# A change to a kernel

A Trainium2 kernel in raw Bass. Each change is traced through the code before it is run; then its result is given, and at the end why.

## The inputs

From the reference program:

~~~python
D_MODEL = 1024
BATCH = 1
SEQ = 1024
DEPTH = 1
GRID_W = 64
WIN_R = 8
WIN_C = 16
NA_HEADS = 8
NA_HEAD_DIM = D_MODEL // 16
NA_WIDTH = NA_HEADS * NA_HEAD_DIM
GLA_HEADS = 4
GLA_DK = D_MODEL // 16
GLA_DV = D_MODEL // 8
GLA_KEY_WIDTH = GLA_HEADS * GLA_DK
GLA_VAL_WIDTH = GLA_HEADS * GLA_DV
GLA_RANK = 16
GLA_TAU = 16.0
HGRN_HEADS = 4
HGRN_DK = 128
HGRN_DV = D_MODEL // 8
HGRN_KEY_WIDTH = HGRN_HEADS * HGRN_DK
HGRN_VAL_WIDTH = HGRN_HEADS * HGRN_DV
CHUNK = 16
N_BRANCHES = 3
PROJ_SIZES = (NA_WIDTH, NA_WIDTH, NA_WIDTH,
              GLA_KEY_WIDTH, GLA_KEY_WIDTH, GLA_VAL_WIDTH, GLA_VAL_WIDTH, 2 * GLA_RANK,
              HGRN_KEY_WIDTH, 2 * HGRN_KEY_WIDTH, HGRN_VAL_WIDTH, HGRN_VAL_WIDTH,
              N_BRANCHES * D_MODEL)
PROJ_WIDTH = sum(PROJ_SIZES)
FFN_HIDDEN = ((8 * D_MODEL // 3 + 255) // 256) * 256
N_MOD = 6
RMS_EPS = 1e-6
NEG_INF = -1e30
F_FLOOR = 1e-30
kernel_name = 'hybrid_na_gla_hgrn2_encoder'
_drawn_inputs = setup_inputs
def setup_inputs(seed: int = 0) -> dict:
    key = jax.random.key(seed)
    ks = jax.random.split(key, 24)
    nrm = lambda k, shape, scale: jax.random.normal(k, shape, jnp.float32) * scale
    return {
        'x': nrm(ks[0], (BATCH, SEQ, D_MODEL), 1.0),
        'c': nrm(ks[1], (BATCH, D_MODEL), 1.0),
        'w_ada': nrm(ks[2], (DEPTH, D_MODEL, N_MOD * D_MODEL), D_MODEL ** -0.5),
        'b_ada': nrm(ks[3], (DEPTH, N_MOD * D_MODEL), 0.02),
        'norm1_w': 1.0 + nrm(ks[4], (DEPTH, D_MODEL), 0.02),
        'w_in': nrm(ks[5], (DEPTH, D_MODEL, PROJ_WIDTH), D_MODEL ** -0.5),
        'na_rpb': nrm(ks[6], (DEPTH, NA_HEADS, 2 * WIN_R - 1, 2 * WIN_C - 1), 0.1),
        'gla_lr_up': nrm(ks[7], (DEPTH, 2, GLA_RANK, GLA_KEY_WIDTH), GLA_RANK ** -0.5),
        'gla_lr_bias': nrm(ks[8], (DEPTH, 2, GLA_KEY_WIDTH), 0.02),
        'gla_norm_w': 1.0 + nrm(ks[9], (DEPTH, GLA_DV), 0.02),
        'hgrn_lb_logits': nrm(ks[10], (DEPTH, 2 * HGRN_KEY_WIDTH), 1.0),
        'hgrn_norm_w': 1.0 + nrm(ks[11], (DEPTH, HGRN_DV), 0.02),
        'w_proj_na': nrm(ks[12], (DEPTH, NA_WIDTH, D_MODEL), NA_WIDTH ** -0.5),
        'w_proj_gla': nrm(ks[13], (DEPTH, GLA_VAL_WIDTH, D_MODEL), GLA_VAL_WIDTH ** -0.5),
        'w_proj_hgrn': nrm(ks[14], (DEPTH, HGRN_VAL_WIDTH, D_MODEL), HGRN_VAL_WIDTH ** -0.5),
        'w_out': nrm(ks[15], (DEPTH, D_MODEL, D_MODEL), D_MODEL ** -0.5),
        'norm2_w': 1.0 + nrm(ks[16], (DEPTH, D_MODEL), 0.02),
        'w_ffn_gate': nrm(ks[17], (DEPTH, D_MODEL, FFN_HIDDEN), D_MODEL ** -0.5),
        'w_ffn_up': nrm(ks[18], (DEPTH, D_MODEL, FFN_HIDDEN), D_MODEL ** -0.5),
        'w_ffn_down': nrm(ks[19], (DEPTH, FFN_HIDDEN, D_MODEL), FFN_HIDDEN ** -0.5),
        'final_norm_w': 1.0 + nrm(ks[20], (D_MODEL,), 0.02),
    }
def setup_inputs(seed=0):
    import zlib
    import numpy as np
    out = dict(_drawn_inputs(seed))
    spreads = {}
    factors = {'norm1_w': 4.489,
     'na_rpb': 79.175,
     'gla_lr_bias': 22.076,
     'gla_norm_w': 25.45,
     'hgrn_norm_w': 26.31,
     'norm2_w': 17.354,
     'final_norm_w': 24.605}
    for name, (base, spread) in spreads.items():
        noise = np.random.default_rng([zlib.crc32(name.encode()), seed]).standard_normal(out[name].shape)
        drawn = base * np.exp(spread * noise) if base else spread * noise
        out[name] = __import__('jax').numpy.asarray(drawn.astype(out[name].dtype))
    for name, factor in factors.items():
        out[name] = (out[name] * factor).astype(out[name].dtype)
    return out
~~~

## The kernel

This version passes the check below. Parts that the changes do not touch are left out, as marked.

~~~python
import concourse.bass as bass
from concourse import mybir
from contextlib import ExitStack
F32 = mybir.dt.float32
F32R = mybir.dt.float32r
U8 = mybir.dt.uint8
ACT = mybir.ActivationFunctionType
ALU = mybir.AluOpType
P = 128
D_MODEL = 1024
T = 1024
KD = 8
HALF = 512
NC = 8
LEVELS = [64, 32, 16, 8, 4, 2, 1]
NQ = 2 * len(LEVELS)
NADA = 16
EPS = 1e-6
F_FLOOR = 1e-30
LN_SPLIT = 2.0 ** -50
KF = 11
# ... lines 22 to 40 stand in the diff
    "diff_ready": (0, dict(hgrn_in=2, hgrn=NQ + 2, hgrn_last=NQ, gla=2 + NQ)),
    "exp_ready": (0, dict(hgrn=2 + NQ, gla=2 + NQ)),
    "ksum_ready": (0, dict(hgrn=1)),
    "kdec_ready": (0, dict(hgrn=2, gla=2)),
# ... lines 45 to 51 left out
    "acc_ready": (0, dict(out=2, dn1=2)),
    "sum_done": (0, dict(n2=1, fin=1)),
    "rstd_ready": (0, dict(pre=1, n2=1, fin=1)),
    "norm_ready": (0, dict(pre=8, n2=8, fin=8)),
# ... lines 56 to 78 stand in the diff
    "y_st1": (0, dict(out=1, dn0=1)),
    "out_st": (0, dict(fin=8)),
}
# ... lines 82 to 87 stand in the diff
    for name, (first, per) in PLAN.items():
        n, base[name] = first, {}
        for st in TRIPS:
            base[name][st] = n
            n += TRIPS[st] * per.get(st, 0)
    ctx = ExitStack()
    with ctx:
        sems = {k: ctx.enter_context(nc.semaphore(k)) for k in PLAN if k != "tile"}
        sem = lambda name: ctx.enter_context(nc.semaphore(name))
# ... lines 97 to 108 left out
        pool_step, dve_step = sem("pool_step"), sem("dve_step")
        lr_ld = sem("lr_ld")
        cmask_ld = sem("cmask_ld")
        class Pass:
            def __init__(self, e, stage, i=0):
                self.e, self.st, self.i, self.n = e, stage, i, {}
            def at(self, name, n):
                return base[name][self.st] + PLAN[name][1].get(self.st, 0) * self.i + n
            def up(self, name):
                self.n[name] = self.n.get(name, 0) + 1
                return sems[name]
            def wait(self, name, n):
                v = self.at(name, n)
                if isinstance(v, int) and v <= 0:
                    return
                self.e.wait_ge(sems[name], v)
            def wait_dma(self, name, n):
                v = self.at(name, n) * 16
                if isinstance(v, int) and v <= 0:
                    return
                self.e.wait_ge(sems[name], v)
            def tile(self, j):
                return self.at("tile", j)
            def tile_half(self, j):
                b, k = base["tile"][self.st], TILES[self.st]
                return b // 2 + (k // 2) * self.i + j // 2
            def wait_evac(self, j):
                self.e.wait_ge(tile_free[j % 2], self.tile_half(j) + 1)
            def wait_tile(self, j):
                self.e.wait_ge(tile_done, self.tile(j) + 1)
            def free_tile(self, ins, j):
                ins.then_inc(tile_free[j % 2], 1)
                self.wait_evac(j)
            def own(self, ins, name):
                ins.then_inc(self.up(name), 1)
                self.e.wait_ge(sems[name], self.at(name, self.n[name]))
            def free(self, ins, name, use):
                ins.then_inc(sems[name], 1)
                self.e.wait_ge(sems[name], self.at(name, use + 1))
            def end(self):
                for k, v in self.n.items():
                    TALLY[(k, self.st)] = v
# ... lines 151 to 154 left out
        def at(name, offset, shape, dt=F32):
# ... lines 156 to 162 left out
        WR = sb("WR", [P, 2, 2, KF, P], F32R)
        RAW = sb("RAW", [P, 2, KF, P])
        hs_at = place[0]
        HS = sb("HS", [P, 16, T], F32R)
# ... lines 167 to 169 left out
        BIG = at("BIG", z_at, [P, 24, T], F32R)
        px_at = z_at + 22 * T * 4
        PX = at("PX", px_at, [P, 2, NC, P + 1])
        CB = at("CB", px_at + 2 * NC * (P + 1) * 4, [P, T])
        LR = at("LR", px_at + (2 * NC * (P + 1) + T) * 4, [32, T])
        sb("rest_of_LR", [P, 16])
        PRM = sb("PRM", [P, NPRM])
        MOD = sb("MOD", [P, 48])
        SCL = sb("SCL", [P, 2, KD])
        MT = sb("MT", [P, 8])
# ... lines 180 to 182 left out
        CM = sb("CM", [P, 2, P])
        LUP = sb("LUP", [32, 2, P])
        AN = sb("AN", [P, 2, NC])
        SM = sb("SM", [P, 16])
        MASKF = at("MASKF", hs_at + 10 * T * 4, [P, len(LEVELS), P])
        ONES, IDENT = CM[:, 0, :], CM[:, 1, :]
        zt = lambda k: ZT[:, k, :]
        PD = [ctx.enter_context(nc.psum_tensor(f"PD{j}", [P, T], F32)) for j in range(2)]
        PG = ctx.enter_context(nc.psum_tensor("PG", [P, T], F32))
        PM = ctx.enter_context(nc.psum_tensor("PM", [P, T], F32))
        gates_dr = nc.dram_tensor("gates_scratch", [24, P, T], F32).ap()
        o_dr = nc.dram_tensor("o_scratch", [12, P, T], F32).ap()
        y_dr = nc.dram_tensor("y_scratch", [8, P, T], F32).ap()
        lr_dr = nc.dram_tensor("lr_scratch", [32, T], F32).ap()
        bias_dr = nc.dram_tensor("bias_scratch", [8, P, 14 * 64], F32).ap()
        Q, K0, K1, F0, F1, V, G = range(7)
        XB = [7, 8, 9, 10]
        A0, VT0, KT0, KT1, QD0, QD1, S0, S1, GB = 11, 12, 13, 14, 15, 16, 17, 18, 19
        LNX = KT1
        QRAW = KT0
        gV = [K1, V]
        gG = [G, 19]
# ... lines 205 to 208 left out
        def px_view(d, s):
            lo = 1 - d
            nb = P // (2 * s)
            v = PX[:, d, :, lo:lo + P].rearrange("p c (b t) -> p c b t", t=2 * s)
            r = PX[:, d, :, s:s + 2 * s * (nb - 1) + 1:2 * s] if nb > 1 else PX[:, d, :, s:s + 1]
            r = r.rearrange("p c (b o) -> p c b o", o=1).to_broadcast([P, NC, nb, 2 * s])
# ... lines 215 to 221 stand in the diff
        NTI = at("NTI", z_at + 9216 * 4, [P, 2, 5 * P])
        NCM = at("NCM", z_at + 10496 * 4, [P, 64 + 5 * P])
        def na_step(k):
            t = k % 8
            us = range(0, 4) if t < 2 else range(4, 8) if t > 5 else range(t - 2, t + 3)
            return k // 8, t, list(us)
# ... lines 228 to 230 left out
        def _(sp):
            sp.dma_start(PRM[:, :], prm).then_inc(const_ld, 16)
            sp.dma_start(CM[:, :, :], cmat).then_inc(const_ld, 16)
            sp.dma_start(MASKF[:, :, :], masks).then_inc(const_ld, 16)
            sp.dma_start(CB[:, :], cvec.to_broadcast([P, T])).then_inc(const_ld, 16)
            for k in range(4):
                sp.dma_start(ZT[:, 4 * k:4 * k + 4, :], w_ada[:, 4 * k:4 * k + 4, :]).then_inc(ada_pre[k], 16)
                if k == 0:
                    sp.dma_start(ZT[:, 16:24, :], xt).then_inc(x_ld, 16)
                    sp.dma_start(RAW[:, 1, 0:KD, :], w_lr).then_inc(w_raw[1], 16)
            def load(c, j, src):
# ... lines 242 to 259 stand in the diff
                    c = Pass(sp, st, i)
                    for j in range(per):
                        load(c, j, src[bass.ds(i * per + j, 1)])
        @block.gpsimd
        def _(pool):
            pool.sem_inc(w_raw[0], 16)
# ... lines 266 to 270 left out
            def split(slot, kt, n, half, inc):
                pool.wait_ge(w_raw[slot], 16 * (half + 1))
                if not (isinstance(n, int) and n - 1 <= 0):
                    pool.wait_ge(tile_done, n - 1)
                pool.sem_inc(pool_step, 1)
                raw, hi, lo = RAW[:, slot, 0:kt, :], WR[:, slot, 0, 0:kt, :], WR[:, slot, 1, 0:kt, :]
                pool.tensor_copy(hi, raw).then_inc(w_hi, inc)
# ... lines 278 to 284 stand in the diff
                    for j in range(2):
                        split(j, kt, i * 2 + (b + j), i + b // 2, 1)
        @block.tensor
        def _(pe):
            def dense(c, j, kt, mov, lo_at, each=None):
                pe.wait_ge(w_ready, c.tile(j) + 1)
                pe.wait_ge(tile_free[j % 2], c.tile_half(j))
                s = j % 2
                for k in range(kt):
                    if each is not None:
                        Pass(pe, each[0]).wait("lo_ready", each[1] + k + 1)
                    for n, (w, x) in enumerate(((0, 0), (0, lo_at), (1, 0))):
                        for h in range(2):
                            last = pe.matmul(PD[s][:, h * HALF:(h + 1) * HALF], WR[:, s, w, k, :],
                                             mov[:, k + x, h * HALF:(h + 1) * HALF],
                                             start=(k == 0 and n == 0), stop=(k == kt - 1 and n == 2))
                last.then_inc(tile_done, 1)
            def sum_squares(c, src):
                for ct in range(KD):
                    c.wait("sq_ready", ct + 1)
                    for h in range(2):
                        last = pe.matmul(PG[:, h * HALF:(h + 1) * HALF], ONES, src(ct)[:, h * HALF:(h + 1) * HALF],
                                         start=(ct == 0), stop=(ct == KD - 1))
                    last.then_inc(c.up("sq_used"), 1)
            def total(c, acc):
                for h in range(2):
                    last = pe.matmul(PG[:, h * HALF:(h + 1) * HALF], ONES, acc[:, h * HALF:(h + 1) * HALF],
                                     start=True, stop=True)
                last.then_inc(c.up("sum_done"), 1)
# ... lines 314 to 317 left out
            for k in range(KD):
                c.wait("lo_ready", k + 1)
                for n, (w, x) in enumerate(((0, 0), (0, KD), (1, 0))):
                    for h in range(2):
                        last = pe.matmul(PD[1][:, h * HALF:(h + 1) * HALF], WR[:, 1, w, k, :],
# ... lines 323 to 326 left out
            def turn(c, src, use):
                c.wait("misc_free", use)
                for n in range(NC):
                    last = pe.transpose(PM[:, n * P:(n + 1) * P], src[:, n * P:(n + 1) * P], IDENT)
                last.then_inc(c.up("misc_done"), 1)
# ... lines 332 to 350 left out
            def states(c, use, d, heads):
                c.wait("misc_free", use)
                KT = zt(KT0 + d)
# ... lines 354 to 358 left out
            def outputs(c, use, rows, vt, a):
                c.wait("misc_free", use)
                for n in range(NC):
# ... lines 362 to 367 left out
                    for m, (l, r) in enumerate(terms):
                        last = pe.matmul(PM[:, cols], l, r, start=(m == 0), stop=(m == len(terms) - 1))
                last.then_inc(c.up("misc_done"), 1)
            def head_sums(c, use, nth, sq):
                c.wait("osq_ready", nth + 1)
                for h in range(2):
                    c.wait(f"gram_free{h}", use)
                    pe.matmul(PG[:, h * HALF:(h + 1) * HALF], ONES, zt(sq)[:, h * HALF:(h + 1) * HALF],
                              start=True, stop=True).then_inc(c.up("gram_done"), 1)
# ... lines 377 to 381 left out
            def hgrn_head(c):
# ... lines 383 to 389 left out
                c.wait("misc_free", 3)
# ... lines 391 to 400 left out
                outputs(c, 5, ALL, VT0, A0)
                head_sums(c, 8, 0, A0)
                c.end()
            with pe.Fori(0, TRIPS["hgrn"]) as i:
# ... lines 405 to 412 stand in the diff
                    c.wait("misc_free", d)
                    for h in range(2):
# ... lines 415 to 426 stand in the diff
                c.wait("misc_free", 6)
                for d in range(2):
                    states(c, 6 + d, d, list(zip(ROWS, gVT)))
                    gram(c, d, zt(K0), zt(Q), ROWS[d])
                for l in range(len(LEVELS)):
# ... lines 432 to 483 stand in the diff
                for j in range(6):
                    dense(c, j, 4, BIG[:, 8 * (j % 3):8 * (j % 3) + 8, :], 4, ("mid", 4 * (j % 3)))
            with pe.Fori(0, TRIPS["out"]) as i:
                c = Pass(pe, "out", i)
# ... lines 488 to 507 left out
        def _(act):
            act.sem_inc(sems["gram_free0"], 1)
            act.sem_inc(sems["gram_free1"], 1)
            act.sem_inc(sems["misc_free"], 1)
            act.sem_inc(sems["mod_ready"], 1)
            for m in range(3):
                act.sem_inc(sems[f"gate_st{m}"], 16)
            act.sem_inc(sems["o_st"], 16)
            act.sem_inc(tile_free[0], 1)
# ... lines 517 to 534 left out
            for ct in range(KD):
                c.wait("norm_ready", ct + 1)
                c.own(A(HS[:, ct, :], zt(16 + ct), ACT.Identity, bias=MOD[:, ct:ct + 1], scale=SCL[:, 0, ct:ct + 1]), "hi_ready")
            act.wait_ge(tile_done, 2)
            c.own(A(zt(0)[0:32, :], PD[1][0:32, :], ACT.Copy), "act_own")
            act.sem_inc(tile_free[1], 1)
# ... lines 541 to 547 stand in the diff
            def decays(c, d):
                c.wait("diff_ready", EARLY[c.st] + d + 1)
                x, lo = zt(XB[d]), 1 - d
                dst = zt(QD0) if d == 0 else zt(F1)
# ... lines 552 to 554 left out
            def level_exp(c, q):
                s = LEVELS[q // 2]
                c.wait("diff_ready", EARLY[c.st] + 2 + q + 1)
# ... lines 558 to 560 left out
            def store_gate(c, j, m, row, gb):
                c.wait_tile(j)
                c.wait_dma(f"gate_st{m}", c.n.get(f"gate_st{m}", 0))
                c.free_tile(A(zt(gb), PD[j % 2][:, :], ACT.Sigmoid), j)
                act.dma_start(gates_dr[bass.ds(row, 1)].rearrange("n p t -> (n p) t"), zt(gb)
                              ).then_inc(c.up(f"gate_st{m}"), 16)
            def head_out(c, use, nth, ob, sq, rb, gu):
                c.wait("misc_done", use + 1)
# ... lines 569 to 572 left out
                act.sem_inc(sems["gram_free0"], 1)
                act.sem_inc(sems["gram_free1"], 1)
                c.own(A(zt(rb), zt(rb), ACT.Exp, scale=-0.5), "orstd_ready")
            def store_o(c, nth, row, ob):
                c.wait("o_ready", nth + 1)
                act.dma_start(o_dr[bass.ds(row, 1)].rearrange("n p t -> (n p) t"), zt(ob)).then_inc(c.up("o_st"), 16)
            def raw_tile(c, j, dst):
                c.wait_tile(j)
                c.free_tile(A(zt(dst), PD[j % 2][:, :], ACT.Copy), j)
# ... lines 582 to 603 left out
            def decay_tile(c, j, d):
# ... lines 605 to 607 left out
                act.sem_inc(c.up("f_ready"), 1)
# ... lines 609 to 612 left out
            def fill_head(c, j):
                if j < 4:
                    store_gate(c, j, j - 1, c.i * 3 + (j - 1), GB + j - 1)
                elif j < 6:
                    if j == 5:
                        decay_ln(c, 0)
                    c.wait_dma(f"gate_st{j - 4}", 1)
# ... lines 620 to 629 left out
            raw_tile(c, 3, V)
            c.end()
            with act.Fori(0, TRIPS["hgrn"]) as i:
                hgrn_head(Pass(act, "hgrn", i), i, fill_head)
# ... lines 634 to 652 stand in the diff
                    c.own(A(x, x, ACT.Exp, scale=-1.0), "act_own")
# ... lines 654 to 666 stand in the diff
                for hh in range(2):
                    for h in range(2):
                        c.wait("gram_done", 2 * hh + h + 1)
                        c.free(A(zt(gA[hh])[:, h * HALF:(h + 1) * HALF], PG[:, h * HALF:(h + 1) * HALF], ACT.Copy, scale=2.0),
# ... lines 671 to 719 stand in the diff
            for n in range(12):
                if n % 4 == 0:
                    act.wait_ge(o_ld[n // 4], 16)
                c.own(A(BIG[:, 8 * (n // 4) + n % 4, :], H2[:, n, :], ACT.Copy), "hi_ready")
            c.end()
            with act.Fori(0, TRIPS["merge"]) as i:
                c = Pass(act, "merge", i)
                for j in range(6):
                    act.wait_ge(tile_free[j % 2], c.tile_half(j))
                    act.dma_start(zt(24 + j % 2), gates_dr[bass.ds(i * 6 + j, 1)].rearrange("n p t -> (n p) t")
                                  ).then_inc(c.up(f"in_ld{j % 2}"), 16)
# ... lines 731 to 736 left out
            with act.Fori(0, TRIPS["out"]) as i:
                c = Pass(act, "out", i)
                for j in range(2):
                    act.wait_ge(tile_free[j], c.tile_half(j))
                    act.dma_start(zt(24 + j), xt[:, bass.ds(i * 2 + j, 1), :].rearrange("p n t -> p (n t)")
                                  ).then_inc(c.up(f"in_ld{j}"), 16)
                for j in range(2):
                    x1 = ZT[:, bass.ds(i * 2 + (16 + j), 1), :].rearrange("p n t -> p (n t)")
                    c.wait_evac(j)
                    act.dma_start(y_dr[bass.ds(i * 2 + j, 1)].rearrange("n p t -> (n p) t"), x1
                                  ).then_inc(c.up(f"y_st{j}"), 16)
# ... lines 748 to 801 left out
        def _(dve):
# ... lines 803 to 875 left out
            def carry(c, use, d):
                c.wait("misc_done", use + 1)
                S = chunked(zt(S0 + d))
                ps = chunked(PM[:, :])
                order = list(range(0, 7)) if d == 0 else list(range(7, 0, -1))
                for m, n in enumerate(order):
                    to = S[:, n + 1 if d == 0 else n - 1, :]
                    if m == 0:
                        ins = dve.tensor_copy(to, ps[:, n, :])
                    else:
                        ins = stt(to, S[:, n, :], AN[:, d, n:n + 1], ps[:, n, :], ALU.mult, ALU.add)
                    if m == len(order) - 1:
                        c.free(ins, "misc_free", use)
                    else:
                        c.own(ins, "dve_own")
# ... lines 891 to 907 left out
            def hgrn_head(c, i, last):
# ... lines 909 to 918 left out
                for q in range(NQ):
                    level_products(c, q, K0, K1)
                    if q == 0:
                        carry(c, 4, 1)
                        c.wait("gram_free0", 1)
                        c.wait("gram_free1", 1)
# ... lines 925 to 951 left out
            cumulate(c, 0)
            cumulate(c, 1)
            c.end()
# ... lines 955 to 962 stand in the diff
                    f, x = zt(F0 + d), zt(XB[d])
                    c.own(stt(x, f, -1.0, f, ALU.mult, ALU.max), "ln_in")
                for d in range(2):
                    c.wait("ln_out", d + 1)
                    f = zt(F0 + d)
# ... lines 968 to 987 stand in the diff
                        if q >= 2:
                            c.wait("gram_done", 4 * (q // 2 + 1))
# ... lines 990 to 1037 stand in the diff
                at = 8 * (n // 4) + n % 4
                c.wait("hi_ready", n + 1)
                c.own(tt(BIG[:, at + 4, :], H2[:, n, :], BIG[:, at, :].bitcast(F32), ALU.subtract), "lo_ready")
            c.end()
# ... lines 1042 to 1112 left out
def kernel(**inputs):
# ... lines 1114 to 1125 left out
    w_ada = a["w_ada"][0].T.reshape(48, P, D_MODEL).transpose(1, 0, 2)
    w = a["w_in"][0]
    w_lr = np.concatenate([w[:, 3072:3104], np.zeros((D_MODEL, P - 32), w.dtype)], axis=1)
    w_lr = pieces(w_lr)[0]
    order = []
    gate = [5664 + (2 - g % 3) * D_MODEL + (g // 3) * P for g in range(24)]
    head = [[3616 + P * h, 4128 + P * h, 3104 + P * h, 4640 + P * h] for h in range(4)]
# ... lines 1133 to 1143 stand in the diff
    w_out = pieces(a["w_out"][0])
    wg, wu, wd = pieces(a["w_ffn_gate"][0]), pieces(a["w_ffn_up"][0]), pieces(a["w_ffn_down"][0])
    w_up = np.stack([wg, wu], axis=1).reshape(2, 2 * KF, P, KD, P)
    w_dn = np.stack([wd[:, :, 0:KF], wd[:, :, KF:2 * KF]])
    lup = np.zeros((2, 32, 2, P), w.dtype)
# ... lines 1149 to 1180 left out
~~~

## The check

Each version is built for the chip and then run in the instruction-level simulator with its race detector on. The run must end, and the outputs must be finite and agree with the reference within bounds. A version can fail by a data race, a semaphore race, a deadlock, NaN or inf, wrong values, a read of memory that it has not written, or a refusal by the build. The simulator fills memory that was never written with NaN and refuses most reads of bytes that still belong to an earlier tile. The race detector takes semaphore waits and drains, with what follows from them, as order. Queue order serves between TensorE's matmuls and transposes, except in the row-tile case below; on another engine it does not order a compute instruction's write after an earlier compute instruction's read, whatever the distance. It also counts as data races, when nothing orders them, two engines on one PSUM bank and 32-partition quadrant, reads included; two matmuls from different row tiles of one tiling mode into one bank and quadrant; and two Pool instructions in which different Q7 cores both read or both write the same 16 partitions, the cores being counted from each operand's start partition. A wait on an engine's compute instruction covers its earlier compute instructions. Most reads of SBUF or PSUM bytes last written under another tensor's name are refused, padding included.

## Change 1, to the kernel above

~~~diff
--- before.py
+++ after.py
@@ -22,19 +22,20 @@
 NEG_INF = -1e30
 PC_C, PC_BADA, PC_N1, PC_N2, PC_NF, PC_GN, PC_HN, PC_LB, PC_ZB = 0, 8, 56, 64, 72, 80, 81, 82, 90
 NPRM = 94
-TRIPS = dict(pre=1, hgrn_in=1, hgrn=3, hgrn_last=1, gla=2, na=4, mid=1, merge=4, mid2=1, out=4, n2=1, up0=11, dn0=4, up1=11, dn1=4, fin=1)
-TILES = dict(pre=2, hgrn_in=4, hgrn=8, hgrn_last=8, gla=8, na=4, merge=6, out=2, up0=2, dn0=2, up1=2, dn1=2)
+TRIPS = dict(pre=1, hgrn_in=1, hgrn=3, hgrn_last=1, gla0=1, gla1=1, na=2, mid=1, merge=4, mid2=1, out=4, n2=1, up0=11, dn0=4, up1=11, dn1=4, fin=1)
+TILES = dict(pre=2, hgrn_in=4, hgrn=8, hgrn_last=8, gla0=10, gla1=10, na=6, merge=6, out=2, up0=2, dn0=2, up1=2, dn1=2)
 PLAN = {
     "tile": (0, TILES),
     "gram_done": (0, dict(hgrn=18, gla=36)),
-    "gram_free0": (1, dict(hgrn=9, gla=18, na=1)),
+    "gram_free0": (1, dict(hgrn=9, gla=18, na=2)),
     "gram_free1": (1, dict(hgrn=9, gla=18)),
-    "misc_done": (0, dict(hgrn=6, gla=10, na=1)),
-    "misc_free": (1, dict(hgrn=6, gla=10, na=1)),
-    "dve_own": (0, dict(pre=37, hgrn_in=26, hgrn=56, hgrn_last=30, gla=50, na=27, merge=2, mid2=1, n2=10)),
+    "misc_done": (0, dict(hgrn=6, gla=10, na=2)),
+    "misc_free": (1, dict(hgrn=6, gla=10, na=2)),
+    "dve_own": (0, dict(pre=37, hgrn_in=26, hgrn=56, hgrn_last=30, gla=50, na=54, merge=2, mid2=1, n2=10)),
     "act_own": (0, dict(pre=4, hgrn_in=4, hgrn=23, hgrn_last=19, gla=22, n2=1, fin=1)),
     "param_ready": (0, dict(pre=1)),
     "sig_ready": (0, dict(hgrn=2, gla=2)),
+    "qk_ready": (0, dict(gla1=2)),
     "f_ready": (0, dict(hgrn_in=2, hgrn=2, hgrn_last=0)),
     "ln_in": (0, dict(hgrn_in=2, hgrn=2, hgrn_last=0, gla=2)),
     "ln_out": (0, dict(hgrn_in=2, hgrn=2, hgrn_last=0, gla=2)),
@@ -56,23 +57,23 @@
     "hi_ready": (0, dict(pre=8, mid=12, mid2=8, n2=8, up0=1, up1=1)),
     "lo_ready": (0, dict(pre=8, mid=12, mid2=8, n2=8, up0=1, up1=1)),
     "merged": (0, dict(merge=2)),
-    "s_done": (0, dict(na=16)),
-    "s_read": (0, dict(na=16)),
-    "pv_done": (0, dict(na=1)),
-    "max_ready": (0, dict(na=16)),
-    "p_exp": (0, dict(na=16)),
-    "p_norm": (0, dict(na=16)),
-    "pt_done": (0, dict(na=16)),
-    "pt_ready": (0, dict(na=16)),
-    "ada_ld0": (0, dict(na=1)),
-    "ada_ld1": (0, dict(na=1)),
-    "mod_ready": (1, dict(na=1)),
+    "s_done": (0, dict(na=32)),
+    "s_read": (0, dict(na=32)),
+    "pv_done": (0, dict(na=2)),
+    "max_ready": (0, dict(na=32)),
+    "p_exp": (0, dict(na=32)),
+    "p_norm": (0, dict(na=32)),
+    "pt_done": (0, dict(na=32)),
+    "pt_ready": (0, dict(na=32)),
+    "ada_ld0": (0, dict(na=2)),
+    "ada_ld1": (0, dict(na=2)),
+    "mod_ready": (1, dict(na=2)),
     "lup_ld": (0, dict(gla=1)),
-    "bias_ld": (0, dict(na=1)),
-    "o_st": (1, dict(hgrn=1, gla=2, na=1)),
-    "gate_st0": (1, dict(hgrn=1, hgrn_last=3, gla=1, na=1)),
-    "gate_st1": (1, dict(hgrn=1, hgrn_last=2, gla=1)),
-    "gate_st2": (1, dict(hgrn=1, hgrn_last=2)),
+    "bias_ld": (0, dict(na=2)),
+    "o_st": (1, dict(hgrn=1, gla=2, na=2)),
+    "gate_st0": (1, dict(hgrn=1, hgrn_last=3, gla0=1, gla1=2)),
+    "gate_st1": (1, dict(hgrn=1, hgrn_last=2, gla0=1, gla1=2)),
+    "gate_st2": (1, dict(hgrn=1, hgrn_last=2, gla1=2)),
     "in_ld0": (0, dict(merge=3, out=1, dn0=1, dn1=1)),
     "in_ld1": (0, dict(merge=3, out=1, dn0=1, dn1=1)),
     "y_st0": (0, dict(out=1, dn0=1)),
@@ -82,6 +83,8 @@
 for _, per in PLAN.values():
     if "hgrn" in per:
         per.setdefault("hgrn_last", per["hgrn"])
+    if "gla" in per:
+        per["gla0"] = per["gla1"] = per.pop("gla")
 TALLY = {}
 def trunk(nc, cvec, prm, masks, cmat, cmask, xt, w_ada, w_lr, w_in, w_proj, w_out, w_up, w_dn, lup, rpb, out):
     base = {}
@@ -215,7 +218,7 @@
             return v, r
         def px_last(d):
             return PX[:, d, :, P:P + 1].to_broadcast([P, NC, P])
-        NQT, NK, NV, NVT, NGB, NW = 0, 1, 2, 3, 11, 14
+        NQT, NK, NV, NVT, NW = 0, 1, 2, 3, 14
         NS = at("NS", z_at + 4 * T * 4, [P, 3, 5 * P])
         NPT = at("NPT", z_at + 6 * T * 4, [P, 2, 5 * P])
         NTR = at("NTR", z_at + 7424 * 4, [P, 2, 14 * 64])
@@ -242,18 +245,18 @@
                 sp.wait_ge(w_ready, c.tile(j) - 1)
                 sp.dma_start(RAW[:, j % 2, 0:src.shape[2], :], src.rearrange("n p k m -> p (n k) m")
                              ).then_inc(w_raw[j % 2], 16)
-            for st in ("hgrn_in", "hgrn", "hgrn_last", "gla", "na"):
+            for st in ("hgrn_in", "hgrn", "hgrn_last", "gla0", "gla1", "na"):
                 per, first = TILES[st], base["tile"][st] - TILES["pre"]
                 with sp.Fori(0, TRIPS[st]) as i:
                     c = Pass(sp, st, i)
                     for j in range(per):
                         load(c, j, w_in[bass.ds(i * per + (first + j), 1)])
-                        if st == "na" and j == 3:
-                            c.wait("mod_ready", 0)
+                        if st == "na" and j % 3 == 2:
+                            c.wait("mod_ready", j // 3)
                             c.wait_evac(0)
                             for a in range(2):
                                 sp.dma_start(ZT[:, NW + 4 * a:NW + 4 * a + 4, :],
-                                             w_ada[:, bass.ds(i * 8 + (NADA + 4 * a), 4), :]).then_inc(sems[f"ada_ld{a}"], 16)
+                                             w_ada[:, bass.ds(i * 16 + (NADA + 8 * (j // 3) + 4 * a), 4), :]).then_inc(sems[f"ada_ld{a}"], 16)
             for st, src, per in (("merge", w_proj, 6), ("out", w_out, 2), ("up0", w_up[0], 2), ("dn0", w_dn[0], 2),
                                  ("up1", w_up[1], 2), ("dn1", w_dn[1], 2)):
                 with sp.Fori(0, TRIPS[st]) as i:
@@ -278,7 +281,7 @@
                 pool.wait_ge(w_hi, n + 1)
                 pool.tensor_tensor(lo, raw, hi.bitcast(F32), ALU.subtract).then_inc(w_ready, inc)
             split(1, KD, 1, 0, 2)
-            for st, kt in (("hgrn_in", 8), ("hgrn", 8), ("hgrn_last", 8), ("gla", 8), ("na", 8), ("merge", 4), ("out", 8), ("up0", 8), ("dn0", KF),
+            for st, kt in (("hgrn_in", 8), ("hgrn", 8), ("hgrn_last", 8), ("gla0", 8), ("gla1", 8), ("na", 8), ("merge", 4), ("out", 8), ("up0", 8), ("dn0", KF),
                            ("up1", 8), ("dn1", KF)):
                 with pool.Fori(0, TRIPS[st] * TILES[st] // 2) as i:
                     b = base["tile"][st]
@@ -405,8 +408,7 @@
                 hgrn_head(Pass(pe, "hgrn", i))
             hgrn_head(Pass(pe, "hgrn_last"))
             ROWS = [slice(0, 64), slice(64, 128)]
-            with pe.Fori(0, TRIPS["gla"]) as i:
-                c = Pass(pe, "gla", i)
+            def gla_pair(c, first, fills):
                 c.wait_dma("lup_ld", 1)
                 pe.wait_ge(lr_ld, 16)
                 for d in range(2):
@@ -415,12 +417,12 @@
                         last = pe.matmul(PM[:, h * HALF:(h + 1) * HALF], LUP[:, d, :], LR[:, h * HALF:(h + 1) * HALF],
                                          start=True, stop=True)
                     last.then_inc(c.up("misc_done"), 1)
-                for j in range(4):
+                for j in range(first + 2):
                     dense(c, j, KD, HS, KD)
                 for hh in range(2):
-                    c.wait_evac(2 + hh)
+                    c.wait_evac(first + hh)
                     turn(c, zt(gV[hh]), 2 + hh)
-                dense(c, 4, KD, HS, KD)
+                dense(c, first + 2, KD, HS, KD)
                 for d in range(2):
                     c.wait("kdec_ready", d + 1)
                     turn(c, zt(F0 + d), 4 + d)
@@ -432,52 +434,54 @@
                     c.wait("x_ready", 2 * l + 2)
                     for hh in range(2):
                         level(c, 2 + 2 * l + hh, l, ROWS[hh])
-                    if l in (1, 3, 5):
-                        dense(c, 5 + l // 2, KD, HS, KD)
+                    if l < fills:
+                        dense(c, first + 3 + l, KD, HS, KD)
                 for hh in range(2):
                     c.wait("attn_ready", hh + 1)
                     outputs(c, 8 + hh, ROWS[hh], gVT[hh], gA[hh])
                     head_sums(c, 16 + hh, hh, XB[2 + hh])
                 c.end()
+            gla_pair(Pass(pe, "gla0"), 2, 5)
+            gla_pair(Pass(pe, "gla1"), 0, 7)
             with pe.Fori(0, TRIPS["na"]) as i:
                 c = Pass(pe, "na", i)
-                for j in range(3):
-                    dense(c, j, KD, HS, KD)
-                c.wait_evac(2)
-                turn(c, zt(NV), 0)
-                dense(c, 3, KD, HS, KD)
-                c.wait("misc_free", 1)
-                c.wait_evac(2)
-                c.wait_evac(3)
-                c.wait("gram_free0", 0)
-                c.wait("gram_free1", 0)
-                for k in range(19):
-                    if k < 16:
-                        if k >= 2:
-                            c.wait("s_read", k - 1)
-                        head, t, us = na_step(k)
-                        rows, n = ROWS[head], len(us) * P
-                        for lo in range(0, n, HALF):
-                            hi = min(n, lo + HALF)
-                            last = pe.matmul(PD[k % 2][:, lo:hi], zt(NQT)[rows, t * P:(t + 1) * P],
-                                             zt(NK)[rows, us[0] * P + lo:us[0] * P + hi], start=True, stop=True)
-                        last.then_inc(c.up("s_done"), 1)
-                    if 2 <= k <= 17:
-                        c.wait("p_norm", k - 1)
+                for u in range(2):
+                    for j in range(3 * u, 3 * u + 3):
+                        dense(c, j, KD, HS, KD)
+                    c.wait_evac(3 * u + 2)
+                    turn(c, zt(NV), u)
+                    c.wait("misc_free", u + 1)
+                    c.wait_evac(3 * u + 1)
+                    c.wait("gram_free0", u)
+                    if u == 0:
+                        c.wait("gram_free1", 0)
+                    for k in range(19):
+                        if k < 16:
+                            if k >= 2:
+                                c.wait("s_read", 16 * u + k - 1)
+                            head, t, us = na_step(k)
+                            rows, n = ROWS[head], len(us) * P
+                            for lo in range(0, n, HALF):
+                                hi = min(n, lo + HALF)
+                                last = pe.matmul(PD[k % 2][:, lo:hi], zt(NQT)[rows, t * P:(t + 1) * P],
+                                                 zt(NK)[rows, us[0] * P + lo:us[0] * P + hi], start=True, stop=True)
+                            last.then_inc(c.up("s_done"), 1)
+                        if 2 <= k <= 17:
+                            c.wait("p_norm", 16 * u + k - 1)
+                            if k >= 3:
+                                c.wait("pt_ready", 16 * u + k - 2)
+                            for m in range(len(na_step(k - 2)[2])):
+                                last = pe.transpose(PM[:, m * P:(m + 1) * P], NS[:, (k - 2) % 3, m * P:(m + 1) * P], IDENT)
+                            last.then_inc(c.up("pt_done"), 1)
                         if k >= 3:
-                            c.wait("pt_ready", k - 2)
-                        for m in range(len(na_step(k - 2)[2])):
-                            last = pe.transpose(PM[:, m * P:(m + 1) * P], NS[:, (k - 2) % 3, m * P:(m + 1) * P], IDENT)
-                        last.then_inc(c.up("pt_done"), 1)
-                    if k >= 3:
-                        c.wait("pt_ready", k - 2)
-                        head, t, us = na_step(k - 3)
-                        rows = ROWS[head]
-                        for m, u in enumerate(us):
-                            last = pe.matmul(PG[rows, t * P:(t + 1) * P], zt(NVT)[:, u * P + rows.start:u * P + rows.stop],
-                                             NPT[:, (k - 3) % 2, m * P:(m + 1) * P],
-                                             start=(m == 0), stop=(m == len(us) - 1))
-                last.then_inc(c.up("pv_done"), 1)
+                            c.wait("pt_ready", 16 * u + k - 2)
+                            head, t, us = na_step(k - 3)
+                            rows = ROWS[head]
+                            for m, kt in enumerate(us):
+                                last = pe.matmul(PG[rows, t * P:(t + 1) * P], zt(NVT)[:, kt * P + rows.start:kt * P + rows.stop],
+                                                 NPT[:, (k - 3) % 2, m * P:(m + 1) * P],
+                                                 start=(m == 0), stop=(m == len(us) - 1))
+                    last.then_inc(c.up("pv_done"), 1)
                 c.end()
             with pe.Fori(0, TRIPS["merge"]) as i:
                 c = Pass(pe, "merge", i)
@@ -541,7 +545,7 @@
             act.dma_start(lr_dr, zt(0)[0:32, :]).then_inc(lr_st, 16)
             act.wait_ge(lr_st, 16)
             c.end()
-            EARLY = dict(hgrn=-2, hgrn_last=-2, gla=0)
+            EARLY = dict(hgrn=-2, hgrn_last=-2, gla0=0, gla1=0)
             def evac_turned(c, dst, use, nth):
                 c.wait("misc_done", nth)
                 c.free(A(dst, PM[:, :], ACT.Copy), "misc_free", use)
@@ -634,19 +638,21 @@
             hgrn_head(Pass(act, "hgrn_last"), 3, lambda c, j: store_gate(c, j, (j - 1) % 3, 9 + (j - 1), GB + (j - 1) % 3))
             act.dma_start(LR[:, :], lr_dr).then_inc(lr_ld, 16)
             for m in range(3):
-                Pass(act, "gla").wait_dma(f"gate_st{m}", 0)
-            Pass(act, "gla").wait_dma("o_st", 0)
-            with act.Fori(0, TRIPS["gla"]) as i:
-                c = Pass(act, "gla", i)
-                act.dma_start(LUP[:, :, :], lup[bass.ds(i, 1)].rearrange("n r d m -> (n r) d m")
+                Pass(act, "gla0").wait_dma(f"gate_st{m}", 0)
+            Pass(act, "gla0").wait_dma("o_st", 0)
+            def gla_pair(c, i, first, fill):
+                act.dma_start(LUP[:, :, :], lup[i]
                               ).then_inc(c.up("lup_ld"), 16)
                 for d in range(2):
                     c.wait("misc_done", d + 1)
-                    c.free(A(zt(F0 + d), PM[:, :], ACT.Identity, bias=PRM[:, bass.ds(i + (PC_ZB + 2 * d), 1)]), "misc_free", d)
-                c.wait_tile(0)
-                c.free_tile(A(zt(Q), PD[0][:, :], ACT.Copy, scale=0.125), 0)
-                c.wait_tile(1)
-                c.free_tile(A(zt(K0), PD[1][:, :], ACT.Copy), 1)
+                    c.free(A(zt(F0 + d), PM[:, :], ACT.Identity, bias=PRM[:, i + PC_ZB + 2 * d:i + PC_ZB + 2 * d + 1]), "misc_free", d)
+                if i == 0:
+                    c.wait_tile(0)
+                    c.free_tile(A(zt(Q), PD[0][:, :], ACT.Copy, scale=0.125), 0)
+                    raw_tile(c, 1, K0)
+                else:
+                    c.own(A(zt(Q), zt(QRAW), ACT.Copy, scale=0.125), "qk_ready")
+                    c.own(A(zt(K0), zt(V), ACT.Copy), "qk_ready")
                 for d in range(2):
                     c.wait("ln_in", d + 1)
                     x = zt(XB[d])
@@ -654,13 +660,12 @@
                     c.own(A(x, x, ACT.Ln, bias=EP[:, 1:2]), "ln_out")
                 for hh in range(2):
                     c.wait_dma(f"gate_st{hh}", 0)
-                    c.wait_tile(2 + hh)
-                    c.free_tile(A(zt(gV[hh]), PD[hh][:, :], ACT.Copy), 2 + hh)
+                    raw_tile(c, first + hh, gV[hh])
                 for hh in range(2):
                     evac_turned(c, zt(gVT[hh]), 2 + hh, 3 + hh)
                 for d in range(2):
                     decays(c, d)
-                c.wait_tile(4)
+                c.wait_tile(first + 2)
                 c.own(A(zt(gG[0]), PD[0][:, :], ACT.Sigmoid), "sig_ready")
                 for d in range(2):
                     evac_turned(c, zt(KT0 + d), 4 + d, 5 + d)
@@ -671,49 +676,53 @@
                                f"gram_free{h}", hh)
                 for q in range(NQ):
                     level_exp(c, q)
-                    if q == 6:
-                        c.wait_tile(5)
+                    if q == 5:
+                        c.wait_tile(first + 3)
                         c.own(A(zt(gG[1]), PD[1][:, :], ACT.Sigmoid), "sig_ready")
-                    if q == 10:
-                        store_gate(c, 6, 0, i * 2 + 16, gV[0])
-                store_gate(c, 7, 1, i * 2 + 17, gV[1])
+                    elif q > 5 and q % 2:
+                        fill(c, first + 3 + (q - 5) // 2)
+                for j in range(first + 8, TILES[c.st]):
+                    fill(c, j)
                 for hh in range(2):
                     head_out(c, 8 + hh, hh, F0 + hh, XB[2 + hh], XB[hh], 16 + hh)
-                    store_o(c, hh, i * 2 + (4 + hh), F0 + hh)
+                    store_o(c, hh, i * 2 + 4 + hh, F0 + hh)
                 c.wait_dma("o_st", 2)
                 c.end()
-            for m in range(2):
+            def fill_pair(c, j):
+                if j < 8:
+                    store_gate(c, j, j - 6, 16 + (j - 6), (K1, KT1)[j - 6])
+                else:
+                    raw_tile(c, j, (QRAW, V)[j - 8])
+            gla_pair(Pass(act, "gla0"), 0, 2, fill_pair)
+            gla_pair(Pass(act, "gla1"), 1, 0, lambda c, j: store_gate(c, j, (j - 4) % 3, 18 + (j - 4), (K1, KT1, KT0)[(j - 4) % 3]))
+            for m in range(3):
                 Pass(act, "na").wait_dma(f"gate_st{m}", 0)
             act.wait_ge(rpb_st, 16 * 16)
             act.dma_start(NCM[:, :], cmask).then_inc(cmask_ld, 16)
             with act.Fori(0, TRIPS["na"]) as i:
                 c = Pass(act, "na", i)
-                act.dma_start(NTR[:, :, :], bias_dr[bass.ds(i * 2, 2)].rearrange("e p x -> p e x")).then_inc(c.up("bias_ld"), 16)
-                c.wait_tile(0)
-                c.free_tile(A(zt(NQT), PD[0][:, :], ACT.Copy, scale=0.125), 0)
-                c.wait_tile(1)
-                c.free_tile(A(zt(NK), PD[1][:, :], ACT.Copy), 1)
-                c.wait_tile(2)
-                c.free_tile(A(zt(NV), PD[0][:, :], ACT.Copy), 2)
-                evac_turned(c, zt(NVT), 0, 1)
-                store_gate(c, 3, 0, i + 20, NGB)
-                for k in range(18):
-                    if k < 16:
-                        n = len(na_step(k)[2]) * P
-                        c.wait("max_ready", k + 1)
-                        p = NS[:, k % 3, 0:n]
-                        c.own(A(p, p, ACT.Exp, bias=SM[:, 4 + k % 2:5 + k % 2], accum_out=SM[:, 8 + k % 2:9 + k % 2]), "p_exp")
-                    if k >= 2:
-                        n = len(na_step(k - 2)[2]) * P
-                        c.wait("pt_done", k - 1)
-                        c.own(A(NPT[:, (k - 2) % 2, 0:n], PM[:, 0:n], ACT.Copy), "pt_ready")
-                c.wait("pv_done", 1)
-                c.free(A(zt(NV), PG[:, :], ACT.Copy), "gram_free0", 0)
-                act.dma_start(o_dr[bass.ds(i + 8, 1)].rearrange("n p t -> (n p) t"), zt(NV)).then_inc(c.up("o_st"), 16)
-                c.wait_dma("o_st", 1)
-                c.end()
-            for m in range(3):
-                Pass(act, "mid").wait_dma(f"gate_st{m}", 0)
+                for u in range(2):
+                    act.dma_start(NTR[:, :, :], bias_dr[bass.ds(i * 4 + 2 * u, 2)].rearrange("e p x -> p e x")).then_inc(c.up("bias_ld"), 16)
+                    c.wait_tile(3 * u)
+                    c.free_tile(A(zt(NQT), PD[u][:, :], ACT.Copy, scale=0.125), 3 * u)
+                    raw_tile(c, 3 * u + 1, NK)
+                    raw_tile(c, 3 * u + 2, NV)
+                    evac_turned(c, zt(NVT), u, u + 1)
+                    for k in range(18):
+                        if k < 16:
+                            n = len(na_step(k)[2]) * P
+                            c.wait("max_ready", 16 * u + k + 1)
+                            p = NS[:, k % 3, 0:n]
+                            c.own(A(p, p, ACT.Exp, bias=SM[:, 4 + k % 2:5 + k % 2], accum_out=SM[:, 8 + k % 2:9 + k % 2]), "p_exp")
+                        if k >= 2:
+                            n = len(na_step(k - 2)[2]) * P
+                            c.wait("pt_done", 16 * u + k - 1)
+                            c.own(A(NPT[:, (k - 2) % 2, 0:n], PM[:, 0:n], ACT.Copy), "pt_ready")
+                    c.wait("pv_done", u + 1)
+                    c.free(A(zt(NV), PG[:, :], ACT.Copy), "gram_free0", u)
+                    act.dma_start(o_dr[bass.ds(i * 2 + (8 + u), 1)].rearrange("n p t -> (n p) t"), zt(NV)).then_inc(c.up("o_st"), 16)
+                    c.wait_dma("o_st", u + 1)
+                c.end()
             c = Pass(act, "mid")
             for b in range(3):
                 act.dma_start(H2[:, 4 * b:4 * b + 4, :], o_dr[4 * b:4 * b + 4].rearrange("n p t -> p n t")).then_inc(o_ld[b], 16)
@@ -955,8 +964,7 @@
             with dve.Fori(0, TRIPS["hgrn"]) as i:
                 hgrn_head(Pass(dve, "hgrn", i), i, False)
             hgrn_head(Pass(dve, "hgrn_last"), 3, True)
-            with dve.Fori(0, TRIPS["gla"]) as i:
-                c = Pass(dve, "gla", i)
+            def gla_pair(c, first):
                 own = lambda ins: c.own(ins, "dve_own")
                 for d in range(2):
                     c.wait("misc_free", d + 1)
@@ -968,20 +976,24 @@
                     own(stt(f, f, 0.0, zt(XB[d]), ALU.min, ALU.subtract))
                     own(ts(f, f, 1.0 / 16.0, None, ALU.mult))
                     cumulate(c, d)
-                c.wait_evac(0)
-                c.wait_evac(1)
+                if first:
+                    c.wait_evac(0)
+                    c.wait_evac(1)
+                else:
+                    c.wait("qk_ready", 2)
                 decayed(c, K0, K0)
                 c.wait("sig_ready", 1)
-                c.free_tile(tt(zt(gG[0]), zt(gG[0]), PD[0][:, :], ALU.mult), 4)
+                c.free_tile(tt(zt(gG[0]), zt(gG[0]), PD[0][:, :], ALU.mult), first + 2)
                 level_diff(c, 0)
                 level_diff(c, 1)
                 carry(c, 6, 0)
-                carry(c, 7, 1)
-                c.wait("gram_free0", 2)
-                c.wait("gram_free1", 2)
                 for q in range(NQ + 2):
                     if q < NQ:
                         level_products(c, q, K0, K0)
+                    if q == 0:
+                        carry(c, 7, 1)
+                        c.wait("gram_free0", 2)
+                        c.wait("gram_free1", 2)
                     if q >= 2 and q % 2 == 0:
                         level_select(c, q // 2 - 1, gA[0], q)
                     if q + 2 < NQ:
@@ -990,48 +1002,51 @@
                         level_diff(c, q + 2)
                     if q >= 2 and q % 2:
                         level_select(c, q // 2 - 1, gA[1], q)
-                    if q == 7:
+                    if q == 5:
                         c.wait("sig_ready", 2)
-                        c.free_tile(tt(zt(gG[1]), zt(gG[1]), PD[1][:, :], ALU.mult), 5)
+                        c.free_tile(tt(zt(gG[1]), zt(gG[1]), PD[1][:, :], ALU.mult), first + 3)
                 for hh in range(2):
                     c.own(dve.memset(SM[:, 15:16], 0.0), "attn_ready")
                 for hh in range(2):
                     finish_head(c, hh, F0 + hh, XB[hh], gG[hh], PC_GN)
                 c.end()
+            gla_pair(Pass(dve, "gla0"), 2)
+            gla_pair(Pass(dve, "gla1"), 0)
             dve.wait_ge(cmask_ld, 16)
             with dve.Fori(0, TRIPS["na"]) as i:
                 c = Pass(dve, "na", i)
                 own = lambda ins: c.own(ins, "dve_own")
-                c.wait_dma("bias_ld", 1)
-                tr = NTR[:, :, :].rearrange("p e (r k) -> p (e r) k", k=64)
-                cm = NCM[:, 0:64].rearrange("p (o k) -> p o k", o=1).to_broadcast([P, 28, 64])
-                own(tt(tr, tr, cm, ALU.add))
-                for e in range(2):
-                    own(tt(NTI[:, e, :], NTR[:, e, P:6 * P], NCM[:, 64:64 + 5 * P], ALU.add))
-                for k in range(17):
-                    if k < 16:
-                        head, t, us = na_step(k)
-                        n = len(us) * P
-                        at = (us[0] - t + 3) * P
-                        bias = NTI[:, head, 0:n] if len(us) == 5 else NTR[:, head, at:at + n]
-                        c.wait("s_done", k + 1)
-                        dve.sem_inc(dve_step, 1)
-                        c.own(dve.tensor_tensor_reduce(NS[:, k % 3, 0:n], PD[k % 2][:, 0:n], bias, 1.0, -3.0e38, ALU.add,
-                                                       ALU.max, SM[:, k % 2:k % 2 + 1]), "s_read")
-                        c.own(ts(SM[:, 4 + k % 2:5 + k % 2], SM[:, k % 2:k % 2 + 1], -1.0, None, ALU.mult), "max_ready")
-                    if k >= 1:
-                        m, p = (k - 1) % 2, NS[:, (k - 1) % 3, 0:len(na_step(k - 1)[2]) * P]
-                        c.wait("p_exp", k)
-                        own(dve.reciprocal(SM[:, 12 + m:13 + m], SM[:, 8 + m:9 + m]))
-                        c.own(ts(p, p, SM[:, 12 + m:13 + m], None, ALU.mult), "p_norm")
-                    if 8 <= k < 16:
-                        t = k - 8
-                        if t % 4 == 0:
-                            c.wait_dma(f"ada_ld{t // 4}", 1)
+                for u in range(2):
+                    c.wait_dma("bias_ld", u + 1)
+                    tr = NTR[:, :, :].rearrange("p e (r k) -> p (e r) k", k=64)
+                    cm = NCM[:, 0:64].rearrange("p (o k) -> p o k", o=1).to_broadcast([P, 28, 64])
+                    own(tt(tr, tr, cm, ALU.add))
+                    for e in range(2):
+                        own(tt(NTI[:, e, :], NTR[:, e, P:6 * P], NCM[:, 64:64 + 5 * P], ALU.add))
+                    for k in range(17):
+                        if k < 16:
+                            head, t, us = na_step(k)
+                            n = len(us) * P
+                            at = (us[0] - t + 3) * P
+                            bias = NTI[:, head, 0:n] if len(us) == 5 else NTR[:, head, at:at + n]
+                            c.wait("s_done", 16 * u + k + 1)
                             dve.sem_inc(dve_step, 1)
-                        own(dve.tensor_tensor_reduce(zt(NW + t), zt(NW + t), CB[:, :], 1.0, 0.0, ALU.mult, ALU.add, MT[:, t:t + 1]))
-                c.own(tt(MOD[:, bass.ds(i * 8 + NADA, 8)], MT[:, :], PRM[:, bass.ds(i * 8 + (PC_BADA + NADA), 8)], ALU.add),
-                      "mod_ready")
+                            c.own(dve.tensor_tensor_reduce(NS[:, k % 3, 0:n], PD[k % 2][:, 0:n], bias, 1.0, -3.0e38, ALU.add,
+                                                           ALU.max, SM[:, k % 2:k % 2 + 1]), "s_read")
+                            c.own(ts(SM[:, 4 + k % 2:5 + k % 2], SM[:, k % 2:k % 2 + 1], -1.0, None, ALU.mult), "max_ready")
+                        if k >= 1:
+                            m, p = (k - 1) % 2, NS[:, (k - 1) % 3, 0:len(na_step(k - 1)[2]) * P]
+                            c.wait("p_exp", 16 * u + k)
+                            own(dve.reciprocal(SM[:, 12 + m:13 + m], SM[:, 8 + m:9 + m]))
+                            c.own(ts(p, p, SM[:, 12 + m:13 + m], None, ALU.mult), "p_norm")
+                        if 8 <= k < 16:
+                            t = k - 8
+                            if t % 4 == 0:
+                                c.wait_dma(f"ada_ld{t // 4}", u + 1)
+                                dve.sem_inc(dve_step, 1)
+                            own(dve.tensor_tensor_reduce(zt(NW + t), zt(NW + t), CB[:, :], 1.0, 0.0, ALU.mult, ALU.add, MT[:, t:t + 1]))
+                    c.own(tt(MOD[:, bass.ds(i * 16 + (NADA + 8 * u), 8)], MT[:, :], PRM[:, bass.ds(i * 16 + (PC_BADA + NADA + 8 * u), 8)], ALU.add),
+                          "mod_ready")
                 c.end()
             c = Pass(dve, "mid")
             for n in range(12):
@@ -1133,11 +1148,11 @@
     order += head[0]
     for h in range(4):
         order += [5152 + P * h] + (gate[3 * h:3 * h + 3] + head[h + 1] if h < 3 else gate[9:16])
-    for p in range(2):
-        order += [1536 + P * p, 1792 + P * p, 2048 + 2 * P * p, 2048 + 2 * P * p + P, 2560 + 2 * P * p, 2560 + 2 * P * p + P]
-        order += gate[16 + 2 * p:18 + 2 * p]
+    gla = [[1536 + P * p, 1792 + P * p] + [2048 + 2 * P * p, 2048 + 2 * P * p + P, 2560 + 2 * P * p, 2560 + 2 * P * p + P]
+           for p in range(2)]
+    order += gla[0] + gate[16:18] + gla[1][0:2] + gla[1][2:] + gate[18:24]
     for p in range(4):
-        order += [P * p, 512 + P * p, 1024 + P * p] + [gate[20 + p]]
+        order += [P * p, 512 + P * p, 1024 + P * p]
     w_in = pieces(np.concatenate([w[:, o:o + P] for o in order], axis=1))
     pr = [pieces(a[f"w_proj_{b}"][0]) for b in ("hgrn", "gla", "na")]
     w_proj = np.stack([pr[n % 3][n // 3] for n in range(24)])
~~~

### Trace

1. The hunks, in order.
- Stages: `gla` (2 trips, 8 tiles) becomes `gla0` and `gla1` (10 tiles each), `na` 4×4 becomes 2×6. Per-trip `na` counts double, `gate_st*` are redistributed, `qk_ready` is new, and a loop renames the `gla` key.
- SP: load stages; `w_ada` loads at `j % 3 == 2` into ZT 14..21.
- Pool: stage list.
- PE: `gla_pair(c, first, fills)`, `na` with inner `u`; PD, PM, PG.
- ACT: `gla_pair`, with fills into K1 (2), KT1 (14), KT0 (13), V (5); `na` with `u`; the gate waits move from `mid` to `na`.
- DVE: `qk_ready` wait, `carry(c, 7, 1)` moved behind products 0, second sigmoid at q 5, `na` with `u`.
- Host: column order.

2. Tile totals. Before: 4+24+8+16+16 = 68 columns of `w_in`. After: 4+24+8+10+10+12 = 68. Bases: pre 0, hgrn_in 2, hgrn 6, hgrn_last 30, gla0 38, gla1 48, na 58, merge 70. All are even, so `b // 2 + (k // 2) * self.i + j // 2` and Pool's `i + b // 2` stay exact.

3. Column order. `gla[0]` gives Q,K,V,V,G,G as gla0 tiles 0..5, `gate[16:18]` tiles 6,7, pair 1's Q,K tiles 8,9. gla1 gets V,V,G,G as 0..3 and `gate[18:24]` as 4..9.
PE in gla0: `range(first + 2)` = 0..3, then 4, then `first+3+l` for l 0..4 = 5..9. In gla1: 0,1, then 2, then 3..9 for l 0..6.
ACT in gla0: q=5 takes 5; q=7,9,11,13 fill 6,7,8,9; `range(10, 10)` is empty. In gla1: q=5 takes 3, the odd q fill 4..7, the tail 8,9. Gate rows are 16,17 and 18..23, matching the columns. Parity: G1 is tile 5 or 3, both PD[1]; G0 is 4 or 2, both PD[0].

4. Does PE block on a PD slot whose release depends on PE? gla0, l=2: dense(7) needs tile 5 freed by DVE at q=5. DVE reaches that after `c.wait("gram_done", 4 * (q // 2 + 1))` = 12, the initial 4 plus levels 0 and 1, both already issued. It also needs sigmoid 2, which ACT issues after `level_exp(5)`, whose diff came at DVE q=3 (gram_done 8). Free.
l=3: the PD[0] tile needs the tile two earlier freed at ACT q=7; diff 7 is at DVE q=5. l=4 needs ACT q=9 (diff at DVE q=7, gram_done 16 = level 2). gla1, l=5 needs ACT q=11 (gram_done 20 = level 3); l=6 needs ACT q=13 (gram_done 24 = level 4). Every dependency points to an earlier PE level, so there is no cycle.

5. The moved carry. PE's `states` for d=1 waits for misc_free 7, which carry use 6 gives before the q loop. ACT's exp 0 needs the gram of d=1, behind those states; DVE products 0 need exp 0. Carry use 7 then needs misc_done 8, already issued by PE. Only `outputs(c, 8 + hh, ...)` needs misc_free 8. The `gram_free` waits precede the first `level_select` at q=2. Closed; `hgrn_head` has the same shape with `carry(c, 4, 1)`.

6. Fill buffers. Is KT1 or KT0 still read when ACT overwrites it at q≥7? The readers are `states`, reading `zt(KT0 + d)`, issued before all levels. ACT first waits for `tile_done` of a dense issued after them, and a wait on a PE instruction covers its earlier ones. K1 and V were turned before that too. The bodies of `level_select` and `finish_head` are left out; their printed arguments name gA, F0+hh, XB, gG, and no 13, 14, 2 or 5.
gla1 reuse: K1 (m=0) for j=4 then j=7; `store_gate` waits for `c.n.get(...)` = 1 store before the second. gla0's stores from K1 and KT1 are waited for by `c.wait_dma(f"gate_st{hh}", 0)` before gV and KT1 are rewritten. Counts: gate_st0 1+2, gate_st1 1+2, gate_st2 0+2, as in PLAN.

7. Q and K carried across pairs. Does anything reach Q or K0 too early? ACT's own copies from QRAW and V use `c.own(..., "qk_ready")`, which waits for completion, so the later ACT writes to V and KT0 are ordered after those reads; queue order alone would not do. The raw tiles were written through `free_tile`, which waits too. gla0's DVE and PE readers of Q and K0 precede o_ready and the output misc_done that ACT waited for. In gla1 DVE waits `c.wait("qk_ready", 2)` before `decayed`, and the base of qk_ready is 0. PE's `gram` reads K0 and Q after `c.wait_evac(first + hh)`; those ACT evacuations follow the waited copies. Ordered.

8. `lup[i]` with an integer has shape [32, 2, P], as LUP. gla1's lup_ld target is (1+1)·16; LUP's gla0 readers are behind misc_done. The PRM slices are one column wide.

9. `na` projection. u=0: tiles 0,1,2 on PD0, PD1, PD0. u=1: 3,4,5 on PD1, PD0, PD1, so `PD[u]` is right for tile 3u. PE's score matmuls wait for evac 3u+2, which shares parity with tile 3u and covers NQT, and evac 3u+1, which covers NK. Does dense(3) hit scores that DVE is still reading? PE waited p_norm 16 at k=17; DVE's last s_read precedes that p_norm. Closed.

10. `na` accumulators. `turn` at u=1 writes PM after `pt_ready` 16, awaited at k=18; the first pt transpose waits misc_free u+1. PG at u=1 waits `gram_free0` u=1, given by ACT's copy `free(..., u)`. ACT rewrites NQT, NK, NTR and NV after pv_done u+1 and o_st u+1. NS[0] at u=1: DVE waits for s_done 17, which covers the transpose of k=15. Inner `u` is not shadowed: the key-tile variable is now `kt`. DVE's own count: 3+16+8 = 27 per u, 54 per trip. s_done and its kin: 32.

11. `w_ada` loads. i=0: j=2 waits mod_ready 1 (the initial one), j=5 waits 2. i=1: 3 and 4. DVE raises 2 after u=0 and 3 after u=1, so ZT 14..21 is free before each load. Could SP starve u=1? Tiles 3..5 are loaded before the wait at j=5, and u=0 needs only 0..2 plus the load issued at j=2. The largest column start is 16+16+8+4 = 44, width 4, total 48. ZT 14 may hold gla1's gate source: ACT waits for all three gate_st before `na`, and SP waits `c.wait_evac(0)`, an ACT release after that. Ordered.

12. Removed blocks. The `mid` gate waits now stand before `na`, and no gate store follows, so merge reads finished rows. NCM, NTR and NTI lie in ZT 7.25..10.94, clear of NW at 14. o_dr rows are 8..11 through `i * 2 + (8 + u)`, and bias rows `i * 4 + 2 * u` take 0..7 in pairs.

13. Weighing. No fault is found. The riskiest new access is ACT's copy from V into K0 followed by the overwrite of V in the same pass, closed by `c.own(A(zt(K0), zt(V), ACT.Copy), "qk_ready")`, whose wait precedes the overwrite. Next is ACT's early overwrite of KT0 and KT1, closed by `c.wait_tile(j)` on a dense behind the states. The remaining doubt lies in helper bodies that are left out. The forecast is a pass.

Verdict before the run: it passes the check (chance of passing: 88 in 100).

### Result

The version passed the check.

## Why change 1 passed

A near version deadlocked:

~~~text
DeadlockException: Deadlock detected!
simulate(): machine quiescent with 15 timeline(s) still parked — deadlock:
  Core 0: DVE waits for PE, PE waits for DVE.
  The program has branches, so an instruction said to be still to come may never run.
  Core 0: DVE is stuck at I-9716 (EventSemaphore, just before kernel.py:1034): s_done (Sem131) is 4 and must be >= 5. PE I-4631 (Matmult, kernel.py:466) adds 1 on each pass of its loop, and PE is stuck in that loop at I-4664; 31 more instructions would add to it.
[cut]
~~~

From that version to this one:

~~~diff
--- before.py
+++ after.py
@@ -478,6 +478,6 @@
                             head, t, us = na_step(k - 3)
                             rows = ROWS[head]
-                            for m, u in enumerate(us):
-                                last = pe.matmul(PG[rows, t * P:(t + 1) * P], zt(NVT)[:, u * P + rows.start:u * P + rows.stop],
+                            for m, kt in enumerate(us):
+                                last = pe.matmul(PG[rows, t * P:(t + 1) * P], zt(NVT)[:, kt * P + rows.start:kt * P + rows.stop],
                                                  NPT[:, (k - 3) % 2, m * P:(m + 1) * P],
                                                  start=(m == 0), stop=(m == len(us) - 1))
~~~

The easiest place to break was the name `u` in the tensor engine's `na` block. The new outer loop `for u in range(2)` feeds `c.wait("s_read", 16 * u + k - 1)`, while the old code also used `u` for the key tile in the weighted-value matmuls. The line that keeps it right is `for m, kt in enumerate(us):`.

The near version kept `for m, u in enumerate(us):`. At k = 3 it runs `na_step(0)`, whose `us` is 0..3, so `u` ends at 3. At k = 4 the tensor engine then waits for `s_read` 16·3 + 3 = 51 instead of 3. Only four score groups, k = 0..3, have raised `s_done`, so DVE can give at most 4 and waits at `c.wait("s_done", 16 * u + k + 1)` for 5. The message prints exactly this: `s_done` is 4 and must be >= 5, and each engine waits for the other. The parked `s_read` wait is derived from the code, since the message is cut.

The rule is from the code: the outer index must survive the k loop. With `kt`, `s_read` is awaited as 1..14 in the first pass and 17..30 in the second, for k = 2..15 in the first trip, values that DVE reaches.

The trace in hindsight. The forecast was right. Step 10 decided it: "Inner `u` is not shadowed: the key-tile variable is now `kt`", which is precisely the line the near version lacked. It did not work out the value 51 that the old name would have produced. Steps 4, 9 and 11 recount correctly. Step 6 rested partly on the left-out bodies of `level_select` and `finish_head`; step 8 rests on printed code, `lup = np.zeros((2, 32, 2, P), w.dtype)`. The pass in the simulator settles step 6 for this check, along with the doubt about helper bodies in step 13. How it behaves on a chip is not run.

To carry over. When a block is wrapped in a new Python loop whose index enters semaphore targets, check every inner loop of the block for a variable of the same name, and recompute the first wait after that inner loop.
